# A change to a kernel

A Trainium2 kernel in Tile for eight cores. Each change is traced through the code before it is run; then its result is given, and at the end why.

## The inputs

From the reference program:

~~~python
D_MODEL = 1024
BATCH = 1
SEQ = 256
DEPTH = 2
GRID_W = 64
CTX_LEN = 256
M_HEADS = 4
M_DQK = 128
M_DV = 256
M_CHUNK = 64
M_QK = M_HEADS * M_DQK
M_V = M_HEADS * M_DV
M_GATES = 2 * 2 * M_HEADS
A_HEADS = 8
A_KV_HEADS = 2
A_GROUP = A_HEADS // A_KV_HEADS
A_HD = 128
A_Q = A_HEADS * A_HD
A_KV = A_KV_HEADS * A_HD
Q_BLOCK = 128
ROPE_THETA = 10000.0
C_WIDTH = D_MODEL
CONV_K = 3
D_FF = 4 * D_MODEL
N_MOD = 6
EPS = 1e-6
COL_SIZES = (M_QK, M_QK, M_V, M_V, M_GATES, A_Q, A_KV, A_KV, C_WIDTH, C_WIDTH, C_WIDTH, D_MODEL, D_MODEL, D_MODEL)
IN_COLS = sum(COL_SIZES)
kernel_name = 'hybrid_mlstm_gqa_shortconv_prefix_block'
_drawn_inputs = setup_float32
def setup_float32(seed: int = 0) -> dict:
    key = jax.random.key(0)
    ks = jax.random.split(key, 24)
    nrm = jax.random.normal
    f32 = jnp.float32
    ib = 0.1 * nrm(ks[8], (DEPTH, 2, 1, M_HEADS), f32)
    fb = 3.0 + jnp.linspace(0.0, 3.0, M_HEADS, dtype=f32)[None, None, None, :] + 0.1 * nrm(ks[9], (DEPTH, 2, 1, M_HEADS), f32)
    return {
        'x': nrm(ks[0], (BATCH, SEQ, D_MODEL), f32),
        'c': nrm(ks[1], (BATCH, D_MODEL), f32),
        'ctx': nrm(ks[2], (BATCH, CTX_LEN, D_MODEL), f32),
        'c_ctx': nrm(ks[3], (D_MODEL,), f32),
        'w_ada': nrm(ks[4], (DEPTH, D_MODEL, N_MOD * D_MODEL), f32) * (0.5 * D_MODEL ** -0.5),
        'b_ada': 0.02 * nrm(ks[5], (DEPTH, N_MOD * D_MODEL), f32),
        'norm1': 1.0 + 0.05 * nrm(ks[6], (DEPTH, D_MODEL), f32),
        'norm2': 1.0 + 0.05 * nrm(ks[7], (DEPTH, D_MODEL), f32),
        'w_in': nrm(ks[10], (DEPTH, D_MODEL, IN_COLS), f32) * D_MODEL ** -0.5,
        'mlstm_gate_b': jnp.concatenate([ib, fb], axis=2),
        'mlstm_norm': 1.0 + 0.05 * nrm(ks[11], (DEPTH, M_V), f32),
        'q_norm': 1.0 + 0.05 * nrm(ks[12], (DEPTH, A_HD), f32),
        'k_norm': 1.0 + 0.05 * nrm(ks[13], (DEPTH, A_HD), f32),
        'conv_w': nrm(ks[14], (DEPTH, CONV_K, C_WIDTH), f32) * CONV_K ** -0.5,
        'w_proj_m': nrm(ks[15], (DEPTH, M_V, D_MODEL), f32) * M_V ** -0.5,
        'w_proj_a': nrm(ks[16], (DEPTH, A_Q, D_MODEL), f32) * A_Q ** -0.5,
        'w_proj_c': nrm(ks[17], (DEPTH, C_WIDTH, D_MODEL), f32) * C_WIDTH ** -0.5,
        'w_out': nrm(ks[18], (DEPTH, D_MODEL, D_MODEL), f32) * D_MODEL ** -0.5,
        'w_up': nrm(ks[19], (DEPTH, D_MODEL, D_FF), f32) * D_MODEL ** -0.5,
        'w_down': nrm(ks[20], (DEPTH, D_FF, D_MODEL), f32) * D_FF ** -0.5,
        'final_norm': 1.0 + 0.05 * nrm(ks[21], (D_MODEL,), f32),
    }
def setup_float32(seed=0):
    import zlib
    import numpy as np
    out = dict(_drawn_inputs(seed))
    spreads = {}
    factors = {'mlstm_norm': 8.0, 'q_norm': 8.0, 'k_norm': 8.0}
    for name, (base, spread) in spreads.items():
        noise = np.random.default_rng([zlib.crc32(name.encode()), seed]).standard_normal(out[name].shape)
        drawn = base * np.exp(spread * noise) if base else spread * noise
        out[name] = __import__('jax').numpy.asarray(drawn.astype(out[name].dtype))
    for name, factor in factors.items():
        out[name] = (out[name] * factor).astype(out[name].dtype)
    return out
def setup_inputs():
    return {k: jnp.asarray(v).astype(jnp.bfloat16) for k, v in setup_float32(0).items()}
~~~

## The kernel

This version passes the check below.

~~~python
import numpy as np
import concourse.bass as bass
from concourse import mybir
BF = mybir.dt.bfloat16
F32 = mybir.dt.float32
I32 = mybir.dt.int32
AF = mybir.ActivationFunctionType
OP = mybir.AluOpType
AX = mybir.AxisListType
EPS = 1e-6
COL = dict(mq=0, mk=512, mv=1024, mo=2048, mg=3072, aq=3088, ak=4112, av=4368,
           u=4624, gb=5648, gc=6672, ga=7696, gB=8720, gC=9744)
GROUPS = [list(range(8))]
MAGIC = float(0x5F3759DF)
NEG = -1.0e30
def input_shard_spec():
    return {}
def _tables():
    pos = np.arange(256)
    inv = 10000.0 ** (-np.arange(32, dtype=np.float32) / 32.0)
    ang = np.stack([pos // 64, pos % 64], -1).astype(np.float32)[:, :, None] * inv.astype(np.float32)
    cs, sn = np.cos(ang), np.sin(ang)
    cosf = np.stack([cs, cs], 2).reshape(256, 128)
    sinf = np.stack([-sn, sn], 2).reshape(256, 128)
    rope = np.stack([cosf, sinf], 1).reshape(2, 128, 2, 128).transpose(1, 0, 2, 3)
    i = np.arange(128)
    le = i[:, None] <= i[None, :]
    ge = i[:, None] >= i[None, :]
    al = np.ones((128, 128), bool)
    no = np.zeros((128, 128), bool)
    m = np.zeros((2, 2, 2, 128, 128), np.float32)
    ok = {(0, 0, 0): le, (0, 0, 1): no, (0, 1, 0): ge, (0, 1, 1): al,
          (1, 0, 0): al, (1, 0, 1): le, (1, 1, 0): no, (1, 1, 1): ge}
    for (h, d, j), v in ok.items():
        m[h, d, j] = np.where(v, 0.0, NEG)
    mask = m.transpose(0, 3, 1, 2, 4).reshape(2, 128, 512)
    return rope.astype(np.float32).reshape(128, 512), mask
def kernel(tc, ins, outs):
    K(tc, ins, outs).run()
class K:
    def __init__(self, tc, ins, outs):
        self.tc, self.ins, self.outs, self.nc = tc, ins, outs, tc.nc
        self.last_mm = {}
    def mm(self, out, lhsT, rhs, start, stop, key):
        tc, nc = self.tc, self.nc
        i = nc.tensor.matmul(out, lhsT, rhs, start=start, stop=stop)
        self._chain(i, key)
        return i
    def tr(self, out, in_, ident, key):
        i = self.nc.tensor.transpose(out, in_, ident)
        self._chain(i, key)
        return i
    def _chain(self, i, key):
        k = id(key)
        if k in self.last_mm:
            self.tc.add_manual_dep(i.ins, self.last_mm[k][0].ins.name, mybir.DependencyInfo(
                mybir.DependencyClass.NoSync, mybir.DependencyReason.DATA), reason="bank order")
        self.last_mm[k] = (i, key)
    def psum(self, dt=F32):
        self.np_ = getattr(self, "np_", 0) + 1
        n = 512 if dt == F32 else 1024
        return self.pp.tile([128, n], dt, name=f"ps{self.np_}", tag="ps")
    def sb(self, shape, dt, name, tag=None, bufs=None):
        kw = {}
        if bufs:
            kw["bufs"] = bufs
        return self.pool.tile(shape, dt, name=name, tag=tag or name, **kw)
    def keep(self, shape, dt, name):
        d = self.__dict__.setdefault("kept", {})
        if name not in d:
            d[name] = self.sb(shape, dt, name)
        return d[name]
    def rsqrt(self, src, shape, scale, name):
        v = self.nc.vector
        x = self.sb(shape, F32, name + "x", tag="nwx", bufs=2)
        y = self.sb(shape, F32, name + "y", tag="nwy", bufs=2)
        t = self.sb(shape, F32, name + "t", tag="nwt", bufs=2)
        v.tensor_scalar(x[:], src, scale, EPS, op0=OP.mult, op1=OP.add)
        v.tensor_scalar(t[:].bitcast(I32), x[:].bitcast(I32), 1, None, op0=OP.logical_shift_right)
        v.tensor_scalar(y[:].bitcast(I32), t[:].bitcast(I32), -1.0, MAGIC, op0=OP.mult, op1=OP.add)
        for _ in range(3):
            v.scalar_tensor_tensor(t[:], y[:], -0.5, y[:], op0=OP.mult, op1=OP.mult)
            v.tensor_tensor(t[:], t[:], x[:], op=OP.mult)
            v.scalar_tensor_tensor(y[:], t[:], 1.5, y[:], op0=OP.add, op1=OP.mult)
        return y
    def run(self):
        tc, nc, ins = self.tc, self.nc, self.ins
        self.pid = pid = nc.partition_id()
        self.head = pid // 2
        self.half = pid % 2
        with tc.tile_pool(name="sb", bufs=1) as self.pool, \
                tc.tile_pool(name="w", bufs=1) as self.wp, \
                tc.tile_pool(name="ps", bufs=8, space=bass.MemoryType.PSUM) as self.pp:
            self.body()
    def load_win(self, l):
        nc, ins, wp, pid = self.nc, self.ins, self.wp, self.pid
        w = ins["w_in"]
        def src(c0, off, n):
            return w[l, :, bass.ds(off + c0, n)].rearrange("(k p) c -> p k c", p=128)
        W = {}
        W["mg"] = wp.tile([128, 8, 16], BF, name=f"wmg{l}", tag="wmg")
        nc.sync.dma_start(out=W["mg"][:], in_=w[l, :, 3072:3088].rearrange("(k p) c -> p k c", p=128))
        for nm, n, off in (("mk", 128, self.head * 128), ("mq", 128, self.head * 128), ("mv", 256, self.head * 256)):
            W[nm] = wp.tile([128, 8, n], BF, name=f"w{nm}{l}", tag="w" + nm)
            nc.sync.dma_start(out=W[nm][:], in_=src(COL[nm], off, n))
        W["at"] = wp.tile([128, 8, 384], BF, name=f"wat{l}", tag="wat")
        kv = (pid // 4) * 128
        for j, (nm, off) in enumerate((("aq", pid * 128), ("ak", kv), ("av", kv))):
            nc.sync.dma_start(out=W["at"][:, :, j * 128:(j + 1) * 128], in_=src(COL[nm], off, 128))
        for nm in ("u", "gc", "gb"):
            W[nm] = wp.tile([128, 8, 128], BF, name=f"w{nm}{l}", tag="w" + nm)
            nc.sync.dma_start(out=W[nm][:], in_=src(COL[nm], pid * 128, 128))
        W["mo"] = wp.tile([128, 8, 256], BF, name=f"wmo{l}", tag="wmo")
        nc.sync.dma_start(out=W["mo"][:], in_=src(COL["mo"], self.head * 256, 256))
        for nm in ("gC", "gB", "ga"):
            W[nm] = wp.tile([128, 8, 128], BF, name=f"w{nm}{l}", tag="w" + nm)
            nc.sync.dma_start(out=W[nm][:], in_=src(COL[nm], pid * 128, 128))
        return W
    def load_post(self, l, W):
        nc, ins, wp, pid = self.nc, self.ins, self.wp, self.pid
        for nm, key in (("pc", "w_proj_c"), ("pa", "w_proj_a"), ("pm", "w_proj_m")):
            W[nm] = wp.tile([128, 8, 128], BF, name=f"w{nm}{l}", tag="w" + nm)
            nc.sync.dma_start(out=W[nm][:], in_=ins[key][l, :, bass.ds(pid * 128, 128)].rearrange("(k p) c -> p k c", p=128))
        W["out"] = wp.tile([128, 1024], BF, name=f"wout{l}", tag="wout")
        nc.sync.dma_start(out=W["out"][:], in_=ins["w_out"][l, bass.ds(pid * 128, 128), :])
        W["up"] = wp.tile([128, 8, 512], BF, name=f"wup{l}", tag="wup")
        nc.sync.dma_start(out=W["up"][:], in_=ins["w_up"][l, :, bass.ds(pid * 512, 512)].rearrange("(k p) c -> p k c", p=128))
        W["down"] = wp.tile([128, 4, 1024], BF, name=f"wdown{l}", tag="wdown")
        nc.sync.dma_start(out=W["down"][:], in_=ins["w_down"][l, bass.ds(pid * 512, 512), :].rearrange("(j p) c -> p j c", p=128))
    def body(self):
        tc, nc, ins, pid = self.tc, self.nc, self.ins, self.pid
        sb, psum = self.sb, self.psum
        from concourse.masks import make_identity
        self.ident = ident = sb([128, 128], BF, "ident")
        identf = sb([128, 128], F32, "identf")
        make_identity(nc, identf[:])
        nc.vector.tensor_copy(ident[:], identf[:])
        self.ones = sb([128, 128], BF, "ones")
        nc.vector.memset(self.ones[:], 1.0)
        self.onef = sb([128, 512], F32, "onef")
        nc.vector.memset(self.onef[:], 1.0)
        self.sel = sb([128, 2, 128], F32, "sel")
        for d in range(2):
            nc.vector.tensor_copy(self.sel[:, d, :], identf[:, 32 * d:32 * d + 1].to_broadcast([128, 128]))
        rows = sb([128, 128], BF, "rows")
        nc.vector.memset(rows[:], 0.0)
        q = nc.sync
        q.dma_start(out=rows[0:8, :], in_=ins["c"][0, :].rearrange("(k p) -> k p", p=128))
        q.dma_start(out=rows[8:16, :], in_=ins["c_ctx"][:].rearrange("(k p) -> k p", p=128))
        ada = {}
        wada = ins["w_ada"]
        tagof = ["pc", "pa"] + ["up"] * 4 + ["down"] * 4 + ["pm", "out"]
        up_t = self.wp.tile([128, 8, 512], BF, name="ada_up", tag="wup")
        dn_t = self.wp.tile([128, 4, 1024], BF, name="ada_dn", tag="wdown")
        for n in range(12):
            if n < 2 or n == 10:
                t = self.wp.tile([128, 8, 128], BF, name=f"ada{n}", tag="w" + tagof[n])
                ada[n] = t[:]
            elif n < 6:
                ada[n] = up_t[:, (n - 2) * 2:(n - 1) * 2, :].rearrange("p a (b c) -> p (a b) c", c=128)
            elif n < 10:
                ada[n] = dn_t[:, n - 6, :].rearrange("p (b c) -> p b c", c=128)
            else:
                t = self.wp.tile([128, 1024], BF, name=f"ada{n}", tag="wout")
                ada[n] = t[:].rearrange("p (b c) -> p b c", c=128)
        def load_ada(n):
            l, j = n // 6, n % 6
            q.dma_start(out=ada[n], in_=wada[l, :, bass.ds(pid * 128 + j * 1024, 128)].rearrange("(k p) c -> p k c", p=128))
        load_ada(0)
        load_ada(1)
        xrow = sb([64, 1024], BF, "xrow", tag="gcs")
        q.dma_start(out=xrow[0:32, :], in_=ins["x"][0, bass.ds(pid * 32, 32), :])
        q.dma_start(out=xrow[32:64, :], in_=ins["ctx"][0, bass.ds(pid * 32, 32), :])
        g = nc.gpsimd
        for l in range(2):
            q.dma_start(out=rows[16 + l * 6:22 + l * 6, :],
                        in_=ins["b_ada"][l, :].rearrange("(j c p) -> j c p", c=8, p=128)[:, bass.ds(pid, 1), :].rearrange("j c p -> (j c) p"))
        q.dma_start(out=rows[28:44, :], in_=ins["norm1"][:, :].rearrange("l (k p) -> (l k) p", p=128))
        g.dma_start(out=rows[44:60, :], in_=ins["norm2"][:, :].rearrange("l (k p) -> (l k) p", p=128))
        g.dma_start(out=rows[60:68, :], in_=ins["final_norm"][:].rearrange("(k p) -> k p", p=128))
        g.dma_start(out=rows[68:74, :], in_=ins["conv_w"][:, :, bass.ds(pid * 128, 128)].rearrange("l k p -> (l k) p"))
        self.W = self.load_win(0)
        gbt = sb([128, 2], BF, "gbt")
        nc.vector.memset(gbt[:], 0.0)
        for d in range(2):
            for t in range(2):
                r = 32 * (2 * t + d)
                g.dma_start(out=gbt[r:r + 1, :], in_=ins["mlstm_gate_b"][:, d, t, bass.ds(self.head, 1)].rearrange("l h -> h l"))
        self.gb = sb([128, 2], F32, "gb")
        self.ngb = sb([128, 2], F32, "ngb")
        nc.vector.tensor_copy(self.gb[:], gbt[:])
        nc.vector.tensor_scalar(self.ngb[:], gbt[:], -1.0, None, op0=OP.mult)
        rope_np, mask_np = _tables()
        rope_d = nc.inline_tensor(rope_np, name="rope_tab")
        mask_d = nc.inline_tensor(mask_np, name="mask_tab")
        self.rope = sb([128, 2, 2, 128], F32, "rope")
        maskf = sb([128, 512], F32, "maskf", tag="og")
        g.dma_start(out=maskf[:], in_=mask_d[bass.ds(self.half, 1), :, :].rearrange("a p f -> (a p) f"))
        g.dma_start(out=self.rope[:].rearrange("p a b c -> p (a b c)"), in_=rope_d[:, :])
        self.mask = sb([128, 2, 2, 128], BF, "mask")
        nc.gpsimd.tensor_copy(self.mask[:].rearrange("p a b c -> p (a b c)"), maskf[:])
        qkg_b = sb([128, 2, 2, 128], BF, "qkg_b")
        mgain_b = sb([128, 2, 256], BF, "mgain_b")
        for j, nm in enumerate(("q_norm", "k_norm")):
            g.dma_start(out=qkg_b[:, :, j, :], in_=ins[nm][:, :].partition_broadcast(128))
        g.dma_start(out=mgain_b[:], in_=ins["mlstm_norm"][:, bass.ds(self.head * 256, 256)].partition_broadcast(128))
        self.qkg, self.mgain = qkg_b, mgain_b
        pt = psum(BF)
        self.tr(pt[:, 0:128], rows[:], ident[:], pt)
        cols = sb([128, 128], F32, "cols")
        nc.vector.tensor_copy(cols[:, 16:80], pt[:, 16:80])
        self.cols = cols
        sct = sb([128, 16], F32, "sct")
        nc.scalar.activation(sct[:], pt[:, 0:16], AF.Tanh, scale=0.5)
        cc_ = sb([128, 16], F32, "cc_")
        nc.vector.tensor_scalar(cc_[:], pt[:, 0:16], 0.5, None, op0=OP.mult)
        sc = sb([128, 8, 2], BF, "sc")
        nc.vector.scalar_tensor_tensor(sc[:].rearrange("p k s -> p s k"), sct[:].rearrange("p (s k) -> p s k", s=2), 1.0,
                                       cc_[:].rearrange("p (s k) -> p s k", s=2), op0=OP.add, op1=OP.mult)
        pxt = psum(BF)
        for k in range(8):
            self.tr(pxt[:, k * 64:(k + 1) * 64], xrow[:, k * 128:(k + 1) * 128], ident[0:64, 0:64], pxt)
        self.xres = [sb([128, 8, 32], F32, f"xres{s}") for s in range(2)]
        for s in range(2):
            nc.vector.tensor_copy(self.xres[s][:], pxt[:, 0:512].rearrange("p (k s t) -> p k s t", k=8, s=2)[:, :, s, :])
        big = {}
        modA = sb([128, 8, 2, 2], F32, "modA")
        modB = sb([128, 8, 10, 2], F32, "modB")
        B0 = self.xbufs(0)
        self.G = {}
        with tc.collective(replica_groups=GROUPS, shared_outs=[modA[:], modB[:]] + [t[:] for t in B0.values()], sems=7) as cc:
            self.cc, self.sem_i = cc, 0
            mods = sb([128, 12, 2], F32, "mods")
            pm = psum()
            def do_mod(n):
                for k in range(8):
                    self.mm(pm[:, n * 2:n * 2 + 2], ada[n][:, k, :], sc[:, k, :], k == 0, k == 7, pm)
            for n in range(2):
                do_mod(n)
            bcol = cols[:, 16:28].unsqueeze(2)
            nc.vector.tensor_tensor(mods[:, 0:2, :], pm[:, 0:4].rearrange("p (a b) -> p a b", b=2), bcol[:, 0:2, :].to_broadcast([128, 2, 2]), op=OP.add)
            self.bcast(modA, mods[:, 0:2, :], "R p a b -> S p R a b")
            for n in range(2, 12):
                load_ada(n)
            xs = [self.norm_x(s, self.xres[s], None, 32) for s in range(2)] if False else None
            self.modA, self.modB = modA, modB
            self.make_G(0, 0)
            for s in range(2):
                self.norm_ag(s, self.xres[s], 0, 0, 32, B0["xn1_%d" % s])
            for n in range(2, 12):
                do_mod(n)
            nc.vector.tensor_tensor(mods[:, 2:12, :], pm[:, 4:24].rearrange("p (a b) -> p a b", b=2), bcol[:, 2:12, :].to_broadcast([128, 10, 2]), op=OP.add)
            self.bcast(modB, mods[:, 2:12, :], "R p a b -> S p R a b")
            self.load_post(0, self.W)
            self.mixers(0, B0)
            self.make_G(0, 1)
            self.make_G(1, 0)
            self.make_G(1, 1)
        B0.update(C0 := self.ybufs(0))
        with tc.collective(replica_groups=GROUPS, shared_outs=[t[:] for t in C0.values()], sems=6) as cc:
            self.cc, self.sem_i = cc, 0
            self.post(0, B0)
        W0 = self.W
        self.W = self.load_win(1)
        B1 = self.xbufs(1)
        with tc.collective(replica_groups=GROUPS, shared_outs=[t[:] for t in B1.values()], sems=5) as cc:
            self.cc, self.sem_i = cc, 0
            for s in range(2):
                self.norm_ag(s, self.xres[s], 1, 0, 32, B1["xn1_%d" % s])
            self.load_post(1, self.W)
            self.mixers(1, B1)
        B1.update(C1 := self.ybufs(1))
        with tc.collective(replica_groups=GROUPS, shared_outs=[t[:] for t in C1.values()], sems=6) as cc:
            self.cc, self.sem_i = cc, 0
            self.post(1, B1)
        fin = [sb([128, 8, 128], BF, f"fin{s}", tag=("yc", "ya")[s]) for s in range(2)]
        with tc.collective(replica_groups=GROUPS, shared_outs=[f[:] for f in fin], sems=2) as cc:
            self.cc, self.sem_i = cc, 0
            for s in range(2):
                x = self.xres1[s]
                r = self.stat(x, 16)
                xn = sb([128, 8, 16], F32, "fxn", bufs=2)
                nc.vector.tensor_tensor(xn[:], x[:], r[:].unsqueeze(1).to_broadcast([128, 8, 16]), op=OP.mult)
                xb = sb([128, 8, 16], BF, "fxb", bufs=2)
                nc.vector.tensor_tensor(xb[:], xn[:], self.cols[:, 60:68].unsqueeze(2).to_broadcast([128, 8, 16]), op=OP.mult)
                self.bcast_ap(fin[s][:].rearrange("p k (r t) -> p k r t", r=8), fin[s], xb[:], "R p k t -> S p k R t")
                pf = psum(BF)
                for k in range(8):
                    self.tr(pf[:, k * 128:(k + 1) * 128], fin[s][:, k, :], self.ident[:], pf)
                fs = sb([128, 1024], BF, "fs", bufs=2)
                nc.scalar.copy(fs[:, 0:512], pf[:, 0:512])
                nc.vector.tensor_copy(fs[:, 512:1024], pf[:, 512:1024])
                ov = self.outs[0][0, :, :].rearrange("(r q t) f -> q r t f", r=8, q=2, t=16)
                for r in range(8):
                    pass
                nc.sync.dma_start(out=ov[s], in_=fs[:])
    def xbufs(self, l):
        sb = self.sb
        n = 512 if l == 0 else 256
        T = 256 if l == 0 else 128
        B = {}
        for s in range(2):
            B["xn1_%d" % s] = sb([128, 8, 256], BF, f"xn1_{s}_{l}", tag=f"X{s}")
        for nm in ("yc", "ya", "ym"):
            B[nm] = sb([128, 8, n], BF, f"{nm}{l}", tag=nm)
        return B
    def ybufs(self, l):
        sb = self.sb
        T = 256 if l == 0 else 128
        B = {}
        for s in range(2):
            B["ra%d" % s] = sb([128, 8, 8, T // 8], BF, f"ra{s}_{l}", tag=f"X{s}")
            B["xn2_%d" % s] = sb([128, 8, T], BF, f"xn2_{s}_{l}", tag=("P", "rQ")[s])
            B["rb%d" % s] = sb([128, 8, 8, T // 8], BF, f"rb{s}_{l}", tag=("xo", "rSI")[s])
        return B
    def bcast(self, dst, src, pat, kind="repeat"):
        return self.bcast_ap(dst[:], dst, src, pat, kind)
    def bcast_ap(self, dst_ap, dst, src, pat, kind="repeat"):
        cc = self.cc
        s = cc.sems[self.sem_i]
        self.sem_i += 1
        inc = cc.remote_dma_broadcast_einops(dst_ap, src, remote_sem=s, **{kind: pat})
        cc.wait_inc(s, inc, acquire=[dst_ap])
    def modcol(self, l, j):
        n = l * 6 + j
        if n < 2:
            return self.modA[:, :, n, :]
        return self.modB[:, :, n - 2, :]
    def make_G(self, l, which):
        j = 0 if which == 0 else 3
        g0 = (28 if which == 0 else 44) + l * 8
        G = self.sb([128, 8, 2], F32, f"G{l}{which}")
        self.nc.vector.scalar_tensor_tensor(G[:], self.modcol(l, j + 1), 1.0, self.cols[:, g0:g0 + 8].unsqueeze(2).to_broadcast([128, 8, 2]),
                                            op0=OP.add, op1=OP.mult)
        self.G[l, which] = G
    def stat(self, x, t):
        nc = self.nc
        sq = self.sb([128, 8, 32], BF, "sq", bufs=2)
        nc.scalar.activation(sq[:, :, 0:t], x[:], AF.Square)
        ps = self.psum()
        for k in range(8):
            self.mm(ps[:, 0:t], self.ones[:], sq[:, k, 0:t], k == 0, k == 7, ps)
        return self.rsqrt(ps[:, 0:t], [128, t], 1.0 / 1024, "st")
    def norm_ag(self, s, x, l, which, t, dst, ms=None):
        nc, sb = self.nc, self.sb
        ms = s if ms is None else ms
        bc = lambda ap: ap[:, :, ms:ms + 1].to_broadcast([128, 8, t])
        xg = sb([128, 8, 32], F32, "nxg", bufs=2)
        nc.gpsimd.tensor_tensor(xg[:, :, 0:t], x[:], bc(self.G[l, which][:]), op=OP.mult)
        r = self.stat(x, t)
        nc.vector.tensor_tensor(xg[:, :, 0:t], xg[:, :, 0:t], r[:].unsqueeze(1).to_broadcast([128, 8, t]), op=OP.mult)
        xb = sb([128, 8, t], BF, "nxb", tag=f"nxb{t}", bufs=2)
        nc.vector.tensor_tensor(xb[:], xg[:, :, 0:t], bc(self.modcol(l, 0 if which == 0 else 3)), op=OP.add)
        self.bcast_ap(dst[:].rearrange("p k (r t) -> p k r t", r=8), dst, xb[:], "R p k t -> S p k R t")
    def mixers(self, l, B):
        nc, tc, sb, psum, W, mm = self.nc, self.tc, self.sb, self.psum, self.W, self.mm
        full = l == 0
        ns = 2 if full else 1
        xl, xc = B["xn1_0"], B["xn1_1"]
        seg = (xc, xl)
        v, a_, g = nc.vector, nc.scalar, nc.gpsimd
        xo = sb([128, 8, 2, 128], BF, f"xo{l}", tag="xo")
        v.tensor_copy(xo[:, :, 0, :], xl[:, :, bass.ds(self.half * 128, 128)])
        if full:
            v.tensor_copy(xo[:, :, 1, :], xc[:, :, bass.ds(self.half * 128, 128)])
        wgx = self.keep([128, 8, 128], BF, "wgx")
        if l == 0:
            g.memset(wgx[:], 0.0)
        wv = W["mg"][:].rearrange("p k (d t h) -> p k t d h", d=2, t=2)
        g.tensor_copy(wgx[:].rearrange("p k (t d m) -> p k t d m", t=2, d=2)[:, :, :, :, 0:1], wv[:, :, :, :, bass.ds(self.head, 1)])
        pg = psum()
        for i in range(2):
            for k in range(8):
                mm(pg[:, i * 256:(i + 1) * 256], wgx[:, k, :], seg[i][:, k, :], k == 0, k == 7, pg)
        SI = sb([128, 2, 512], F32, f"rSI{l}", tag="rSI")
        g.memset(SI[:], 0.0)
        SP, IT = SI[:, 0, :], SI[:, 1, :]
        v2 = lambda ap: ap.rearrange("p (s t) -> p s t", s=2)
        a_.activation(SP[0:1, :], pg[64:65, :], AF.Softplus, bias=self.ngb[64:65, l:l + 1], scale=-1.0)
        a_.activation(v2(SP[32:33, :]), v2(pg[96:97, :])[:, :, ::-1], AF.Softplus, bias=self.ngb[96:97, l:l + 1], scale=-1.0)
        v.tensor_scalar(IT[0:1, :], pg[0:1, :], self.gb[0:1, l:l + 1], None, op0=OP.add)
        v.tensor_scalar(v2(IT[32:33, :]), v2(pg[32:33, :])[:, :, ::-1], self.gb[32:33, l:l + 1], None, op0=OP.add)
        NB = sb([128, 512], F32, "rNB")
        v.tensor_tensor_scan(NB[:], self.onef[:], SP[:], 0.0, op0=OP.mult, op1=OP.add)
        A = sb([128, 512], F32, "rA")
        v.tensor_tensor(A[:], IT[:], NB[:], op=OP.add)
        M = sb([128, 512], F32, "rM")
        v.tensor_tensor_scan(M[:], A[:], A[:], 0.0, op0=OP.max, op1=OP.max)
        Q = sb([128, 2, 512], F32, f"rQ{l}", tag="rQ")
        v.tensor_scalar(Q[:, 0, :], M[:], -1.0, None, op0=OP.mult)
        v.tensor_tensor(Q[:, 1, :], NB[:], M[:], op=OP.subtract)
        OWN = sb([128, 2, 2, 128], F32, "rOWN")
        q4 = Q[:].rearrange("p q (s t) -> p (q s) t", s=2)
        o4 = OWN[:].rearrange("p q s t -> p (q s) t")
        v.tensor_copy(o4[:], q4[:, :, bass.ds(self.half * 128, 128)])
        v.tensor_copy(o4[32:33, :, ::-1], q4[32:33, :, bass.ds((1 - self.half) * 128, 128)])
        AR = sb([128, 512], F32, "rAR")
        g.tensor_copy(v2(AR[:]), v2(A[:])[:, :, ::-1])
        pk = psum()
        for i in range(2):
            for k in range(8):
                mm(pk[:, i * 256:(i + 1) * 256], W["mk"][:, k, :], seg[i][:, k, :], k == 0, k == 7, pk)
        kT = sb([128, 512], BF, "kT")
        a_.copy(kT[:], pk[:])
        pq = psum()
        for k in range(8):
            mm(pq[:, 0:128 * ns], W["mq"][:, k, :], xo[:, k, 0:ns, :], k == 0, k == 7, pq)
        qT = sb([128, 2, 128], BF, "qT")
        a_.activation(qT[:, 0:ns, :], pq[:, 0:128 * ns].rearrange("p (s t) -> p s t", t=128), AF.Copy, scale=128.0 ** -0.5)
        VA = self.keep([128, 4, 257], BF, "VA")
        if l == 0:
            g.memset(VA[:, :, 256:257], 1.0)
        for i in range(2):
            pv = psum()
            for j in range(2):
                for k in range(8):
                    mm(pv[:, j * 256:(j + 1) * 256], seg[i][:, k, j * 128:(j + 1) * 128], W["mv"][:, k, :], k == 0, k == 7, pv)
            (a_.copy if i else v.tensor_copy)(VA[:, 2 * i:2 * i + 2, 0:256], pv[:].rearrange("p (j c) -> p j c", j=2))
        pa = []
        ssq = sb([128, 8], F32, "ssq")
        if not full:
            v.memset(ssq[:], 1.0)
        junk = sb([128, 128], F32, "junk")
        junk2 = sb([128, 128], F32, "junk2")
        for i in range(4):
            x = (xl, xl, xc, xc)[i]
            j = i % 2
            p = psum()
            c0 = 0 if (full or i < 2) else 128
            for k in range(8):
                mm(p[:, c0:384], x[:, k, j * 128:(j + 1) * 128], W["at"][:, k, c0:384], k == 0, k == 7, p)
            pa.append(p)
            if c0 == 0:
                a_.activation(junk[:], p[:, 0:128], AF.Square, accum_out=ssq[:, 2 * i:2 * i + 1])
            v.scalar_tensor_tensor(junk2[:], p[:, 128:256], 1.0, p[:, 128:256], op0=OP.mult, op1=OP.mult, accum_out=ssq[:, 2 * i + 1:2 * i + 2]) if False else \
                a_.activation(junk2[:], p[:, 128:256], AF.Square, accum_out=ssq[:, 2 * i + 1:2 * i + 2])
        ra = self.rsqrt(ssq[:], [128, 8], 1.0 / 128, "ra")
        GC = sb([128, 2, 2, 128], F32, "GC")
        GS = sb([128, 2, 2, 128], F32, "GS")
        qg = self.qkg[:, l, :, :]
        for i in range(2):
            g.tensor_tensor(GC[:, i], self.rope[:, i, 0, :].unsqueeze(1).to_broadcast([128, 2, 128]), qg, op=OP.mult)
        qgv = qg.rearrange("p j (a h f) -> p (j a) h f", a=2, h=2)
        for i in range(2):
            for h in range(2):
                sv = self.rope[:, i, 1, :].rearrange("p (a h f) -> p a h f", a=2, h=2)[:, :, h, :]
                for j in range(2):
                    g.tensor_tensor(GS[:, i, j].rearrange("p (a h f) -> p a h f", a=2, h=2)[:, :, h, :], sv, qgv[:, 2 * j:2 * j + 2, 1 - h, :], op=OP.mult)
        XN = sb([128, 2, 2, 128], F32, "XN")
        QK = sb([128, 4, 2, 128], BF, "QK")
        vA = sb([128, 4, 128], BF, "vA")
        for i in range(4):
            a_.copy(vA[:, i, :], pa[i][:, 256:384])
            for j in range(2):
                if i < 2:
                    v.tensor_scalar(XN[:, i, j, :], pa[i][:, j * 128:(j + 1) * 128], ra[:, 2 * i + j:2 * i + j + 1], None, op0=OP.mult)
                elif full or j == 1:
                    v.scalar_tensor_tensor(QK[:, i, j, :], pa[i][:, j * 128:(j + 1) * 128], ra[:, 2 * i + j:2 * i + j + 1], qg[:, j, :], op0=OP.mult, op1=OP.mult)
        XA = sb([128, 2, 2, 128], F32, "XA")
        XB = sb([128, 2, 2, 128], F32, "XB")
        f = lambda ap: ap.rearrange("p a b (x h f) -> p (a b x) h f", x=2, h=2)
        g.tensor_tensor(f(XB[:])[:, :, 0, :], f(XN[:])[:, :, 1, :], f(GS[:])[:, :, 0, :], op=OP.mult)
        v.tensor_tensor(f(XB[:])[:, :, 1, :], f(XN[:])[:, :, 0, :], f(GS[:])[:, :, 1, :], op=OP.mult)
        v.tensor_tensor(XA[:], XN[:], GC[:], op=OP.mult)
        v.tensor_tensor(QK[:, 0:2], XA[:], XB[:], op=OP.add)
        pt = psum(BF)
        qkT = sb([128, 2, 4, 128], BF, "qkT")
        for i in range(4):
            for j in range(2):
                if j == 0 and not full and i >= 2:
                    continue
                self.tr(pt[:, (j * 4 + i) * 128:(j * 4 + i + 1) * 128], QK[:, i, j, :], self.ident[:], pt)
        nq = 4 if full else 2
        v.tensor_copy(qkT[:, 0, 0:nq, :], pt[:, 0:128 * nq].rearrange("p (i t) -> p i t", t=128))
        a_.copy(qkT[:, 1], pt[:, 512:1024].rearrange("p (i t) -> p i t", t=128))
        pgc, pu, pgb = psum(), psum(), psum()
        for nm, p in (("gc", pgc), ("u", pu), ("gb", pgb)):
            for i in range(ns):
                for k in range(8):
                    mm(p[:, i * 256:(i + 1) * 256], W[nm][:, k, :], (xl, xc)[i][:, k, :], k == 0, k == 7, p)
        n = ns * 256
        sv2 = lambda p: p[:, 0:n].rearrange("p (s t) -> p s t", t=256)
        gcs = sb([128, 2, 256], F32, "gcs")
        a_.copy(gcs[:, 0:ns, :], sv2(pgc))
        cu = self.keep([128, 2, 258], F32, "cu")
        if l == 0:
            g.memset(cu[:], 0.0)
        v.tensor_tensor(cu[:, 0:ns, 1:257], sv2(pu), gcs[:, 0:ns, :], op=OP.mult)
        cw = lambda kk: self.cols[:, 68 + 3 * l + kk:69 + 3 * l + kk]
        ct = sb([128, 2, 256], F32, "ctmp")
        g.tensor_scalar(ct[:, 0:ns, :], cu[:, 0:ns, 1:257], cw(1), None, op0=OP.mult)
        v.scalar_tensor_tensor(ct[:, 0:ns, :], cu[:, 0:ns, 0:256], cw(0), ct[:, 0:ns, :], op0=OP.mult, op1=OP.add)
        v.scalar_tensor_tensor(ct[:, 0:ns, :], cu[:, 0:ns, 2:258], cw(2), ct[:, 0:ns, :], op0=OP.mult, op1=OP.add)
        yc = sb([128, 512], BF, "yc_s")
        v.tensor_tensor(yc[:, 0:n].rearrange("p (s t) -> p s t", t=256), ct[:, 0:ns, :], sv2(pgb), op=OP.mult)
        self.bcast(B["yc"], yc[:, 0:n], "R p f -> S p R f")
        sc = 128.0 ** -0.5
        mx = sb([128, 4], F32, "mx")
        nmx = sb([128, 4], F32, "nmx")
        den = sb([128, 4], F32, "den")
        PT = sb([128, 4, 256], BF, "PT")
        PTc = sb([128, 2, 256], BF, "PTc")
        kTf = qkT[:, 1].rearrange("p i t -> p (i t)")
        P = sb([128, 4, 512], BF, f"P{l}", tag="P")
        for i in range(nq):
            s0, nk = (0, 512) if i < 2 else (256, 256)
            if i == 3:
                off = 256
            else:
                p = psum()
                off = 0
            mm(p[:, off:off + nk], qkT[:, 0, i, :], kTf[:, s0:s0 + nk], True, True, p)
            pv_ = p[:, off:off + nk]
            v.tensor_reduce(mx[:, i:i + 1], pv_, axis=AX.X, op=OP.max)
            v.tensor_scalar(nmx[:, i:i + 1], mx[:, i:i + 1], -sc, None, op0=OP.mult)
            a_.activation(P[:, i, 0:nk], pv_, AF.Exp, bias=nmx[:, i:i + 1], scale=sc, accum_out=den[:, i:i + 1])
            v.reciprocal(den[:, i:i + 1], den[:, i:i + 1])
            v.tensor_scalar(P[:, i, 0:nk], P[:, i, 0:nk], den[:, i:i + 1], None, op0=OP.mult)
        p = psum(BF)
        for i in range(2):
            for kt in range(4):
                self.tr(p[:, kt * 256 + i * 128:kt * 256 + (i + 1) * 128], P[:, i, kt * 128:(kt + 1) * 128], self.ident[:], p)
        v.tensor_copy(PT[:].rearrange("p k q -> p (k q)"), p[:])
        if full:
            p = psum(BF)
            for i in range(2):
                for kt in range(2):
                    self.tr(p[:, kt * 256 + i * 128:kt * 256 + (i + 1) * 128], P[:, 2 + i, kt * 128:(kt + 1) * 128], self.ident[:], p)
            a_.copy(PTc[:].rearrange("p k q -> p (k q)"), p[:, 0:512])
        py = psum()
        for kt in range(4):
            mm(py[:, 0:256], vA[:, kt, :], PT[:, kt, :], kt == 0, kt == 3, py)
        if full:
            for kt in range(2):
                mm(py[:, 256:512], vA[:, 2 + kt, :], PTc[:, kt, :], kt == 0, kt == 1, py)
        ya = sb([128, 512], BF, "ya_s")
        a_.copy(ya[:, 0:n], py[:, 0:n])
        self.bcast(B["ya"], ya[:, 0:n], "R p f -> S p R f")
        og = sb([128, 2, 256], F32, "og")
        po = psum()
        for i in range(ns):
            for k in range(8):
                mm(po[:, i * 256:(i + 1) * 256], xo[:, k, i, :], W["mo"][:, k, :], k == 0, k == 7, po)
        a_.activation(og[:, 0:ns, :], po[:, 0:n].rearrange("p (s t) -> p s t", t=256), AF.Tanh, scale=0.5)
        g.tensor_scalar(og[:, 0:ns, :], og[:, 0:ns, :], 0.5, 0.5, op0=OP.mult, op1=OP.add)
        g.tensor_tensor(og[:, 0:ns, :], og[:, 0:ns, :], self.mgain[:, l:l + 1, :].to_broadcast([128, ns, 256]), op=OP.mult)
        pc = psum()
        for d in range(2):
            src = A if d == 0 else AR
            e1 = self.sel[:, d, 0:1]
            for i in range(4):
                mm(pc[:, d * 4 + i:d * 4 + i + 1], src[:, i * 128:(i + 1) * 128], e1, True, True, pc)
            for i in range(ns):
                mm(pc[:, 8 + d * 2 + i:9 + d * 2 + i], OWN[:, 1, 1 - i, :], e1, True, True, pc)
        acol = sb([128, 8], F32, "acol")
        v.tensor_copy(acol[:], pc[:, 0:8])
        flo = sb([128, 2, 2], F32, "flo")
        a_.activation(flo[:, :, 0:ns], pc[:, 8:12].rearrange("p (d s) -> p d s", d=2)[:, :, 0:ns], AF.Exp)
        pS, pS2 = psum(), psum()
        if full:
            mm(pS[:, 0:256], kT[:, 0:128], qT[:, ::-1, :], True, True, pS)
            mm(pS[:, 256:512], kT[:, 128:256], qT[:], True, True, pS)
        else:
            mm(pS[:, 0:128], kT[:, 0:128], qT[:, 0, :], True, True, pS)
            mm(pS[:, 128:256], kT[:, 128:256], qT[:, 0, :], True, True, pS)
        mm(pS2[:, 0:128], kT[:, 256:384], qT[:, 0, :], True, True, pS2)
        mm(pS2[:, 128:256], kT[:, 384:512], qT[:, 0, :], True, True, pS2)
        w1 = 512 if full else 256
        num = {}
        for d in range(2):
            r = slice(0, 128)
            pR, pR2 = psum(), psum()
            on = self.sel[:, d, :]
            if full:
                own = OWN[r, 0, ::-1, :]
                mm(pR[:, 0:256], on, own, True, False, pR)
                mm(pR[:, 0:256], self.ident[:], self.mask[:, d, 0, :].unsqueeze(1).to_broadcast([128, 2, 128]), False, True, pR)
                mm(pR[:, 256:512], on, own, True, False, pR)
                mm(pR[:, 384:512], self.ident[:], self.mask[:, d, 1, :], False, True, pR)
                lo = [(pR[:, 128:384], 0, 256, 0), (pR[:, 256:512], 256, 512, 1), (pR[:, 0:128], 512, 640, 2), (pR2[:, 0:128], 640, 768, 3)]
            else:
                mm(pR[:, 0:128], on, OWN[r, 0, 1, :], True, False, pR)
                mm(pR[:, 0:128], self.ident[:], self.mask[:, d, 0, :], False, True, pR)
                mm(pR[:, 128:256], on, OWN[r, 0, 1, :], True, True, pR)
                lo = [(pR[:, 128:256], 0, 128, 0), (pR[:, 128:256], 128, 256, 1), (pR[:, 0:128], 512, 640, 2), (pR2[:, 0:128], 640, 768, 3)]
            mm(pR2[:, 0:128], on, OWN[r, 0, 1, :], True, False, pR2)
            mm(pR2[:, 0:128], self.ident[:], self.mask[:, d, 1, :], False, True, pR2)
            E = sb([128, 768], BF, f"E{d}")
            for src, c0, c1, i in lo:
                a_.activation(E[:, c0:c1], src, AF.Exp, bias=acol[:, d * 4 + i:d * 4 + i + 1])
            v.tensor_tensor(E[:, 0:w1], pS[:, 0:w1], E[:, 0:w1], op=OP.mult)
            v.tensor_tensor(E[:, 512:768], pS2[:, 0:256], E[:, 512:768], op=OP.mult)
            for s in range(ns):
                p = psum()
                if s == 0:
                    bl = ((128 if full else 0, 0), (256 if full else 128, 1), (512, 2), (640, 3))
                else:
                    bl = ((0, 0), (384, 1))
                for b, (c0, i) in enumerate(bl):
                    mm(p[:, 0:257], E[:, c0:c0 + 128], VA[:, i, :], b == 0, b == len(bl) - 1, p)
                num[d, s] = p
        dn = sb([128, 2, 2], F32, "dn")
        HM = sb([128, 2, 256], F32, "HM")
        hs = sb([128, 2], F32, "hs")
        if not full:
            v.memset(hs[:], 1.0)
        for s in range(ns):
            for d in range(2):
                dc = num[d, s][:, 256:257]
                v.tensor_scalar(dn[:, s, d:d + 1], dc, 0.0, None, op0=OP.add)
            dd = dn[:, s, :]
            v.scalar_tensor_tensor(dd, dd, -1.0, dd, op0=OP.mult, op1=OP.max)
            v.tensor_tensor(dd, dd, flo[:, :, s], op=OP.max)
            v.reciprocal(dd, dd)
            a_.activation(HM[:, s, :], num[0, s][:, 0:256], AF.Copy, scale=dn[:, s, 0:1])
            v.scalar_tensor_tensor(HM[:, s, :], num[1, s][:, 0:256], dn[:, s, 1:2], HM[:, s, :], op0=OP.mult, op1=OP.add)
            hj = sb([128, 256], F32, "hj")
            a_.activation(hj[:], HM[:, s, :], AF.Square, accum_out=hs[:, s:s + 1])
        rh = self.rsqrt(hs[:], [128, 2], 1.0 / 256, "rh")
        YM = sb([128, 2, 256], BF, "YM")
        pt = psum(BF)
        for s in range(ns):
            v.scalar_tensor_tensor(YM[:, s, :], HM[:, s, :], rh[:, s:s + 1], og[:, s, :], op0=OP.mult, op1=OP.mult)
            for dv in range(2):
                c0 = (dv * ns + s) * 128
                self.tr(pt[:, c0:c0 + 128], YM[:, s, dv * 128:(dv + 1) * 128], self.ident[:], pt)
        yms = sb([128, 512], BF, "ym_s")
        a_.copy(yms[:, 0:n], pt[:, 0:n])
        self.bcast(B["ym"], yms[:, 0:n], "R p f -> S p R f")
        self.th = sb([128, 3, 512], F32, "th")
        for b, nm in enumerate(("gC", "gB", "ga")):
            p = psum()
            for i in range(ns):
                for k in range(8):
                    mm(p[:, i * 256:(i + 1) * 256], W[nm][:, k, :], (xl, xc)[i][:, k, :], k == 0, k == 7, p)
            a_.activation(self.th[:, b, 0:n], p[:, 0:n], AF.Tanh, scale=0.5)
    def post(self, l, B):
        nc, sb, psum, W, mm = self.nc, self.sb, self.psum, self.W, self.mm
        v, a_, g = nc.vector, nc.scalar, nc.gpsimd
        full = l == 0
        T = 256 if full else 128
        t = T // 8
        def cols(ap, s):
            if full:
                return ap[:, s * 256:(s + 1) * 256]
            return ap.rearrange("p (r q t) -> p r q t", r=8, q=2)[:, :, s, :]
        def ymk(s, h, dv):
            if full:
                y = B["ym"][:].rearrange("p r (v s t) -> p r v s t", v=2, s=2)
                return y[:, 2 * h:2 * h + 2, dv, s, :]
            y = B["ym"][:].rearrange("p r (v a q t) -> p r v a q t", v=2, a=4, q=2)
            return y[:, 2 * h:2 * h + 2, dv, :, s, :]
        newx = {}
        xin = {}
        xres = self.xres
        ms = (lambda s: s) if full else (lambda s: 0)
        def stage1(s):
            acc = []
            for b, nm in enumerate(("yc", "ya", "ym")):
                p = psum()
                for k in range(8):
                    rhs = ymk(s, k // 2, k % 2) if nm == "ym" else cols(B[nm][:, k, :], s)
                    o = p[:, 0:T] if full or nm == "ym" else p[:, 0:T]
                    mm(o, W["p" + nm[1]][:, k, :], rhs, k == 0, k == 7, p)
                m = sb([128, 256], F32, f"mg{b}", bufs=2)
                th = cols(self.th[:, b, :] if full else self.th[:, b, 0:256], s)
                mv = m[:, 0:T] if full else m[:, 0:T].rearrange("p (r t) -> p r t", r=8)
                pv = p[:, 0:T] if full else p[:, 0:T].rearrange("p (r t) -> p r t", r=8)
                v.scalar_tensor_tensor(mv, th, 1.0, pv, op0=OP.add, op1=OP.mult)
                acc.append(m)
            g.tensor_tensor(acc[0][:, 0:T], acc[0][:, 0:T], acc[1][:, 0:T], op=OP.add)
            mb = sb([128, 256], BF, "mb", bufs=2)
            v.tensor_tensor(mb[:, 0:T], acc[0][:, 0:T], acc[2][:, 0:T], op=OP.add)
            self.partial(s, lambda ct: [(W["out"][:, ct * 128:(ct + 1) * 128], mb[:, 0:T])], B["ra%d" % s], T)
        def resid(s, r, x, j, half, nm):
            p = psum()
            for k in range(8):
                mm(p[:, 0:T], self.ident[:], r[:, k].rearrange("p c t -> p (c t)"), k == 0, k == 7, p)
            gt = self.modcol(l, j)[:, :, ms(s):ms(s) + 1].to_broadcast([128, 8, t])
            xn = sb([128, 8, t], F32, f"{nm}{s}_{l}")
            pv = p[:, 0:T].rearrange("p (c t) -> p c t", c=8)
            v.scalar_tensor_tensor(xn[:], pv, half, gt, op0=OP.mult, op1=OP.mult)
            v.tensor_tensor(xn[:], xn[:], x, op=OP.add)
            return xn
        def stage2(s):
            x = xres[s][:] if full else xres[0][:].rearrange("p c (q t) -> p c q t", q=2)[:, :, s, :]
            newx[s] = resid(s, B["ra%d" % s], x, 2, 0.5, "xm")
            self.norm_ag(s, newx[s], l, 1, t, B["xn2_%d" % s], ms(s))
        def stage3(s):
            h = sb([128, 4, 256], BF, f"hh{s}", tag=("XA", "XB")[s])
            for jj in range(2):
                p = psum()
                for j2 in range(2):
                    j = jj * 2 + j2
                    for k in range(8):
                        mm(p[:, j2 * T:(j2 + 1) * T], W["up"][:, k, j * 128:(j + 1) * 128], B["xn2_%d" % s][:, k, :], k == 0, k == 7, p)
                rl = sb([128, 512], F32, f"rl{jj}", tag=("XN", "QK")[jj])
                a_.activation(rl[:, 0:2 * T], p[:, 0:2 * T], AF.Relu)
                v.tensor_tensor(h[:, jj * 2:jj * 2 + 2, 0:T], p[:, 0:2 * T].rearrange("p (j t) -> p j t", j=2),
                                rl[:, 0:2 * T].rearrange("p (j t) -> p j t", j=2), op=OP.mult)
            self.partial(s, lambda ct: [(W["down"][:, j, ct * 128:(ct + 1) * 128], h[:, j, 0:T]) for j in range(4)], B["rb%d" % s], T)
        def stage4(s):
            nx = resid(s, B["rb%d" % s], newx[s][:], 5, 1.0, "xf")
            xin[s] = nx
        for st in (stage1, stage2, stage3, stage4):
            for s in range(2):
                st(s)
        if full:
            self.xres = [xin[0], xin[1]]
        else:
            self.xres1 = [xin[0], xin[1]]
    def partial(self, s, f, dst, T):
        nc, sb, psum, mm = self.nc, self.sb, self.psum, self.mm
        snd = sb([128, 8, 256], BF, "snd", bufs=2)
        for c2 in range(4):
            p = psum()
            for c in range(2):
                ct = c2 * 2 + c
                ops = f(ct)
                for i, (w, x) in enumerate(ops):
                    mm(p[:, c * T:(c + 1) * T], w, x, i == 0, i == len(ops) - 1, p)
            e = nc.scalar.copy if c2 % 2 else nc.vector.tensor_copy
            e(snd[:, c2 * 2:c2 * 2 + 2, 0:T], p[:, 0:2 * T].rearrange("p (c t) -> p c t", c=2))
        src = snd[:, :, 0:T].rearrange("p c (r t) -> p c r t", r=8)
        self.bcast(dst, src, "R p c S t -> S p R c t", "rearrange")
~~~

## The check

Each version is built for the chip and then run in the instruction-level simulator with its race detector on. The run must end, and the outputs must be finite and agree with the reference within bounds. A version can fail by a data race, a semaphore race, a deadlock, NaN or inf, wrong values, a read of memory that it has not written, or a refusal by the build. The simulator fills memory that was never written with NaN and refuses most reads of bytes that still belong to an earlier tile. Tile gives a tile its slot at its first write; tiles of one tag take their slots in the order in which the code first writes them, while other ready work may be reordered; a deadlock over slots is found when the kernel is built. The race detector takes semaphore waits and drains, with what follows from them, as order. Queue order serves between TensorE's matmuls and transposes, except in the row-tile case below; on another engine it does not order a compute instruction's write after an earlier compute instruction's read, whatever the distance. It also counts as data races, when nothing orders them, two engines on one PSUM bank and 32-partition quadrant, reads included; two matmuls from different row tiles of one tiling mode into one bank and quadrant; and two Pool instructions in which different Q7 cores both read or both write the same 16 partitions, the cores being counted from each operand's start partition. A wait on an engine's compute instruction covers its earlier compute instructions. Most reads of SBUF or PSUM bytes last written under another tensor's name are refused, padding included.

## Change 1, to the kernel above

~~~diff
--- before.py
+++ after.py
@@ -13,6 +13,7 @@
 GROUPS = [list(range(8))]
 MAGIC = float(0x5F3759DF)
 NEG = -1.0e30
+DBG = [f'd_{n}{l}' for l in range(2) for n in ('yc','ya','ym','th','xr0','xr1')]
 def input_shard_spec():
     return {}
 def _tables():
@@ -640,6 +641,14 @@
         full = l == 0
         T = 256 if full else 128
         t = T // 8
+        for nm in ("yc", "ya", "ym"):
+            td = nc.dram_tensor(f"d_{nm}{l}", list(B[nm].shape), BF)
+            nc.sync.dma_start(out=td[:], in_=B[nm][:])
+        td = nc.dram_tensor(f"d_th{l}", [128, 3, 512], F32)
+        nc.sync.dma_start(out=td[:], in_=self.th[:])
+        for i in range(2):
+            td = nc.dram_tensor(f"d_xr{i}{l}", list(self.xres[i].shape), F32)
+            nc.sync.dma_start(out=td[:], in_=self.xres[i][:])
         def cols(ap, s):
             if full:
                 return ap[:, s * 256:(s + 1) * 256]
~~~

### Trace

1. The diff, hunk by hunk.
 - Hunk 1 adds the module list `DBG`, twelve names; it touches no buffer.
 - Hunk 2, at the head of `post`, creates `d_yc`, `d_ya`, `d_ym`, `d_th`, `d_xr0` and `d_xr1` per layer in DRAM and issues six SP-queue DMAs from SBUF: `B[nm][:]`, `self.th[:]` and `self.xres[i][:]`. No semaphore, PSUM bank or pool tag is added.

2. Names. Each name ends in `{l}`, and `post` is called as `self.post(0, B0)` and `self.post(1, B1)`. That gives twelve distinct tensors. `DBG` is used nowhere in the printed code, so it changes nothing.

3. Shapes and dtypes. `list(B[nm].shape)` is [128, 8, 512] BF in layer 0 and [128, 8, 256] in layer 1. `d_th` is [128, 3, 512] F32, as is `th`. `xres` is [128, 8, 32] F32. Every copy keeps its dtype and transposes nothing; the Trainium skill's DMA page routes plain copies to SP, while casts need GpSimd. With 128 partitions outermost, sixteen engines each get few descriptors. SBUF does not grow.

4. Are `B["yc"]`, `B["ya"]` and `B["ym"]` wholly written before the dump? In layer 0 `self.bcast(B["yc"], yc[:, 0:n], "R p f -> S p R f")` has n = 512 and R = 8, covering 8 × 512 columns. In layer 1 n = 256, and `xbufs(1)` makes the tiles with 256 columns. `cc.wait_inc(s, inc, acquire=[dst_ap])` precedes in code, and `stage1` already reads the same tiles afterwards. Covered in both layers.

5. Do later writers of those slots overrun the dumps? Tag `yc` goes `yc0`, `yc1`, then `fin0`; tag `ya` goes to `fin1`. A dump is one more accessor, and a tile's release depends on all its accessors, so the next tile's slot waits for it. SP has no circular wait here: the dumps need only data from `mixers`, which finished earlier in code. The SP loads of `load_win(1)` come later in code and do not feed them. No race or cycle shows.

6. `xres`. In layer 0, `nc.vector.tensor_copy(self.xres[s][:], ...)` writes all 8 × 32 values. In layer 1, `self.xres = [xin[0], xin[1]]` holds the `xf` tiles of `resid`, with t = 256 // 8 = 32; `xn[:]` is written whole by the `scalar_tensor_tensor` and again by the add. Two more reads beside other reads are harmless.

7. `th`, layer 0. `self.th = self.sb([128, 3, 512], F32, "th")` is made in `mixers`. The loop writes `self.th[:, b, 0:n]` for b = 0 (gC), b = 1 (gB) and b = 2 (ga), with n = ns * 256 = 512. All 1536 columns per partition are written, so the first dump reads defined data.

8. `th`, layer 1. `mixers(1, B1)` calls `self.sb` again, not `self.keep`, so a new tile of tag `th` takes the single slot. Here `full` is False, ns = 1 and n = 256. The writes are:
 - b = 0: flat columns 0..255
 - b = 1: flat columns 512..767
 - b = 2: flat columns 1024..1279

 Columns 256..511, 768..1023 and 1280..1535 of the new tile have no writer. The original reader takes `self.th[:, b, 0:256]`, inside the written part. The new `nc.sync.dma_start(out=td[:], in_=self.th[:])` takes all 1536, half of them unwritten.

9. Could the old contents serve, since both tiles are called "th"? The slot's unwritten half still holds layer 0's tanh values, bytes of an earlier tile, and such a read is refused. The unchanged code treats repeated-name tiles accordingly: `ssq` has `v.memset(ssq[:], 1.0)` under `if not full`, and `hs` likewise, before whole-tile reads, whereas tiles meant to persist (`VA`, `cu`, `wgx`) go through `keep`. `th` has neither protection.

10. Does anything fail earlier? Layer 0's six dumps are fully defined, and layer 1's yc, ya and ym dumps precede the `th` dump with full data. The default kind of `nc.dram_tensor` is not in the printed lines and carries no verdict.

11. Weighing. The outputs' arithmetic is untouched, and no unordered pair was found. The one fault is certain on every schedule: the layer 1 dump of `self.th[:]` reads 3 × 256 columns that its tile never wrote. The expected failure is a refused read of earlier-tile bytes at `d_th1`.

Verdict before the run: it reads memory that it has not written, or goes out of bounds (chance of passing: 7 in 100).

### Result

The version read memory that it had not written, or went out of bounds.

~~~text
concourse.bass_interp.WorkerFailure: Worker process crashed during simulation: 1 (exit code 1), 2 (exit code 1), 3 (exit code 1), 5 (exit code 1), 7 (exit code 1), 8 (exit code 1)
Worker 1 raised RuntimeError: Attempt to read data for sbuf tensor th_1871 (id: 250) accessed memory that's potentially conflicting with
- th_899 (line 68, id: 124)
(The other workers' errors are in this exception's `raised`, and on stderr.)
~~~

## Trying a fix

Steps 8 and 9 found this fault: th_1871 (id 250) is layer 1's tile, read by the d_th1 dump; th_899 (id 124, line 68) is layer 0's, still owning the unwritten columns. The dump needs only the 2 * T columns per row that mixers writes.

~~~diff
--- before.py
+++ after.py
@@ -645,6 +645,6 @@
             td = nc.dram_tensor(f"d_{nm}{l}", list(B[nm].shape), BF)
             nc.sync.dma_start(out=td[:], in_=B[nm][:])
-        td = nc.dram_tensor(f"d_th{l}", [128, 3, 512], F32)
-        nc.sync.dma_start(out=td[:], in_=self.th[:])
+        td = nc.dram_tensor(f"d_th{l}", [128, 3, 2 * T], F32)
+        nc.sync.dma_start(out=td[:], in_=self.th[:, :, 0:2 * T])
         for i in range(2):
             td = nc.dram_tensor(f"d_xr{i}{l}", list(self.xres[i].shape), F32)
~~~

T is 256 in layer 0 and 128 in layer 1, so the dump takes 512 and 256 columns per row, exactly the n that mixers writes. No SBUF, PSUM or semaphore is added, and d_th1 halves in DRAM. The two xres dumps that follow in layer 1 read wholly written xf tiles. What remains is a fault in the later dumps or slot releases that the first stop hid, which looks unlikely. Chance of passing: 91 in 100.

The patched version passed the check.

The run confirms that copying only `self.th[:, :, 0:2 * T]` ends the fault and that the other dumps and the slot releases pass in both layers; the patched version was not run on a chip. The patch cures the fault and adds no order. It gives up the 512-column shape of `d_th1`, which now differs from `d_th0`. A memset of the tile in `mixers` under `if not full` was another place to mend it.

## Why change 1 failed

The deciding rule is the check's: most reads of bytes that still belong to an earlier tile are refused, and the `th` dump's read in layer 1 is one of them. In the kernel before the change, `post` read only `self.th[:, b, 0:256]` in layer 1, which kept it inside the written part.

By the code, a chip would copy layer 0's old tanh values into `d_th1`, which no printed line reads; the outputs would not change (not run).

The trace in hindsight. The forecast before the first run was right, and by the real cause. Steps 8 and 9 decided it.

One detail of step 5 is false: not all the dumps need only data from `mixers`. The two `xres` dumps read what `body` wrote in layer 0 and what `resid` wrote in layer 0's `post` for layer 1, as step 6 says. Those writers also come earlier in the code, so the conclusion of step 5 stands.

The result settles the doubt of step 9, whether the shared name "th" would let the old contents serve: it does not. Step 10 left the default kind of `nc.dram_tensor` open; the patched version passed with the same kind of calls, so it does not trouble the check. Step 5's argument on slot release is borne out for the check by that version, which keeps the other dumps. The trace named no second fault, and the run showed none.

To carry over. When a debugging copy, or any other read, takes a whole tile, compare its extent with what the tile's writers fill in each layer, above all where a tag's single slot is reused and the second use writes fewer columns.
